# A change to a kernel

A Trainium2 kernel in raw Bass for eight cores. Each change is traced through the code before it is run; then its result is given, and at the end why.

## The inputs

From the reference program:

~~~python
D_MODEL = 2048
BATCH = 1
SEQ = 512
DEPTH = 1
CHUNK = 64
MEM_LEN = 256
D_MIX = D_MODEL
D_A = D_MIX // 2
D_B = D_MIX - D_A
A_HEADS = 8
A_HEAD_DIM = D_A // A_HEADS
SGU_BLOCK = 128
POOL_WINDOWS = (2, 4, 8, 16)
B_GROUPS = len(POOL_WINDOWS)
B_GROUP_DIM = D_B // B_GROUPS
D_IN = 2 * D_A + D_B
XATTN_HEADS = 4
XATTN_HEAD_DIM = D_MODEL // XATTN_HEADS
PEER_HEADS = 8
PEER_N_KEYS = 128
PEER_N_EXPERTS = PEER_N_KEYS * PEER_N_KEYS
PEER_TOPK = 16
PEER_D_KEY = 256
PEER_HALF = PEER_D_KEY // 2
PEER_TOKEN_BLOCK = 128
EPS = 1e-6
kernel_name = "hybrid_sgu_pool_peer_block"
_drawn_inputs = setup_inputs
def setup_inputs(seed: int = 0) -> dict:
    key = jax.random.key(seed)
    ks = jax.random.split(key, 24)
    f32 = jnp.float32
    D = D_MODEL
    def nrm(k, shape, scale):
        return jax.random.normal(k, shape, f32) * scale
    def gain(k, shape):
        return 1.0 + 0.05 * jax.random.normal(k, shape, f32)
    return {
        "x": nrm(ks[0], (BATCH, SEQ, D), 1.0),
        "mem": nrm(ks[1], (BATCH, MEM_LEN, D), 1.0),
        "g_mix": gain(ks[2], (DEPTH, D)),
        "w_in": nrm(ks[3], (DEPTH, D, D_IN), D ** -0.5),
        "sgu_ln_g": gain(ks[4], (DEPTH, D_A)),
        "sgu_ln_b": nrm(ks[5], (DEPTH, D_A), 0.02),
        "sgu_w": nrm(ks[6], (DEPTH, A_HEADS, SGU_BLOCK, SGU_BLOCK), 0.5 * SGU_BLOCK ** -0.5),
        "sgu_b": gain(ks[7], (DEPTH, A_HEADS, SGU_BLOCK)),
        "pool_w": nrm(ks[8], (DEPTH, B_GROUPS, B_GROUP_DIM, B_GROUP_DIM), B_GROUP_DIM ** -0.5),
        "pool_scale": 0.5 + 0.05 * jax.random.normal(ks[9], (DEPTH, D_B), f32),
        "w_out": nrm(ks[10], (DEPTH, D_MIX, D), D_MIX ** -0.5),
        "g_xattn": gain(ks[11], (DEPTH, D)),
        "g_mem": gain(ks[12], (DEPTH, D)),
        "xattn_w_q": nrm(ks[13], (DEPTH, D, D), D ** -0.5),
        "xattn_w_kv": nrm(ks[14], (DEPTH, D, 2 * D), D ** -0.5),
        "xattn_w_o": nrm(ks[15], (DEPTH, D, D), D ** -0.5),
        "g_peer": gain(ks[16], (DEPTH, D)),
        "peer_w_query": nrm(ks[17], (DEPTH, D, PEER_HEADS * PEER_D_KEY), D ** -0.5),
        "peer_sub_keys": nrm(ks[18], (DEPTH, PEER_HEADS, 2, PEER_N_KEYS, PEER_HALF), PEER_HALF ** -0.5),
        "peer_u": nrm(ks[19], (DEPTH, PEER_N_EXPERTS, D), D ** -0.5),
        "peer_v": nrm(ks[20], (DEPTH, PEER_N_EXPERTS, D), 0.7),
        "g_final": gain(ks[21], (D,)),
    }
def setup_inputs(seed=0):
    import zlib
    import numpy as np
    out = dict(_drawn_inputs(seed))
    spreads = {}
    factors = {'sgu_ln_b': 2.915, 'g_xattn': 2.706}
    for name, (base, spread) in spreads.items():
        noise = np.random.default_rng([zlib.crc32(name.encode()), seed]).standard_normal(out[name].shape)
        drawn = base * np.exp(spread * noise) if base else spread * noise
        out[name] = __import__('jax').numpy.asarray(drawn.astype(out[name].dtype))
    for name, factor in factors.items():
        out[name] = (out[name] * factor).astype(out[name].dtype)
    return out
~~~

## The kernel

This version passes the check below. Parts that the changes do not touch are left out, as marked.

~~~python
from contextlib import ExitStack
import concourse.bass as bass
from concourse import mybir
F32 = mybir.dt.float32
U32 = mybir.dt.uint32
ALU = mybir.AluOpType
ACT = mybir.ActivationFunctionType
AX = mybir.AxisListType.X
P = 128
D = 2048
KT = D // P
CORES = 8
SEQ = 512
TOK = SEQ // CORES
WIN = 2 * TOK
M = 256
MT = M // P
DA = 1024
NA = DA // P
XH = 4
HT = KT // XH
PH = 8
PAIRS = PH // 2
NK = 128
TOPK = 16
NE = NK * NK
TILES = PAIRS * TOPK
EPS = 1e-6
SCALE = float(D // XH) ** -0.5
LOWEST = -3.4e38
ONE = 16384
FOUR = 4
SETS = TILES // FOUR
HALF = TILES // 2
COLS = 512
BLOCK = 4
STAGES = (("v", 2, 4), ("pool", 2, 4), ("u", 2, 4), ("out", 4, 4), ("q", 4, 4), ("key", 16, 1),
          ("val", 4, 4), ("o", 4, 4), ("query", 4, 4))
FIRST, GROUPS, UNIT = {}, [], []
# ... lines 40 to 45 left out
N_UNITS = len(UNIT)
ENDS = {last: e for e, (_, _, last) in enumerate(GROUPS)}
FOLD0 = 4
RAW = 15
ZSLOTS = 3
GRAW = 7
SLOTS = ZSLOTS + GRAW + 1
TAIL = 4
C_GMIX, C_GX, C_GMEM, C_GPEER, C_PSC, C_LNG, C_LNB, C_IOTA = 0, 16, 32, 48, 64, 72, 80, 88
C_ID = 104
C_FOLD = C_ID + P
C_DUP = C_FOLD + TOK
C_ONE = C_DUP + P
N_CONST = C_ONE + P
R_WIN, R_OWN, R_N2, R_N3, R_LN, R_FIN = range(6)
def hybrid_block(nc, wts, x_win, mem_f, const, sgu_w, sgu_b, band, pool_w, keys, g_fin, peer_u, peer_v, out):
    KB = 1024
    base = [(nc.sbuf_base + 127) // 128 * 128]
    def region(nbytes):
        at_ = base[0]
        base[0] += (nbytes + 31) // 32 * 32
        return at_
    def at(name, shape, dt, offset):
        return nc.alloc_sbuf_tensor_at(name, shape, dt, offset=offset)
    r_raw = region(RAW * 8 * KB)
    w_raw = at("w_raw", [P, RAW, BLOCK, COLS], F32, r_raw)
    r_a = region(72 * KB)
    xg = at("xg", [P, KT, WIN], F32, r_a)
    x_fm = at("x_fm", [P, KT, WIN], F32, r_a + 8 * KB)
    x_sq = at("x_sq", [P, KT, WIN], F32, r_a + 16 * KB)
    v_tm = at("v_tm", [P, DA], F32, r_a + 24 * KB)
    xp = at("xp", [P, DA], F32, r_a + 28 * KB)
    poolw = at("poolw", [P, NA, 256], F32, r_a + 32 * KB)
    sguw = at("sguw", [P, NA, TOK], F32, r_a + 40 * KB)
    sgub = at("sgub", [P, NA, TOK], F32, r_a + 42 * KB)
    bands = at("bands", [P, 4, TOK], F32, r_a + 44 * KB)
    u_fm = at("u_fm", [P, NA, TOK], F32, r_a + 46 * KB)
    mixed = at("mixed", [P, NA, TOK], F32, r_a + 48 * KB)
    y_pool = at("y_pool", [P, NA, TOK], F32, r_a + 50 * KB)
    yb = at("yb", [P, NA, TOK], F32, r_a + 52 * KB)
    memt = at("memt", [P, MT, D], F32, r_a)
    z = at("z", [P, KT, XH, TOK], F32, r_a + 16 * KB)
    t_fm = at("t_fm", [P, KT, 2, TOK], F32, r_a + 32 * KB)
    mem_sq = at("mem_sq", [P, D], F32, r_a + 40 * KB)
    r_spread = at("r_spread", [P, MT, P], F32, r_a + 48 * KB)
    memf = at("memf", [P, KT, M], F32, r_a + 56 * KB)
    n3 = at("n3", [P, D], F32, r_a)
    res = at("res", [P, 2, COLS], F32, r_a)
    out_sq = at("out_sq", [P, 2, COLS], F32, r_a + 4 * KB)
    gfin = at("gfin", [P, 2, COLS], F32, r_a + 8 * KB)
    z_slots = [at(f"z_slot{n}", [P, D], F32, r_a + off * KB) for n, off in enumerate((16, 24, 48))]
    hgd = at("hgd", [P, KT, 2, TOK], F32, r_a + 32 * KB)
    keyf = at("keyf", [P, 2 * PH, NK], F32, r_a + 56 * KB)
    foldc = at("foldc", [P, PAIRS, TOPK, TOK], F32, r_a + 56 * KB)
    raw_slots = at("raw_slots", [P, GRAW, D], F32, r_raw)
    hgd_slot = at("hgd_slot", [P, D], F32, r_a + 32 * KB)
    oa = at("oa", [P, TILES, P], F32, r_raw + GRAW * 8 * KB)
    oat = at("oat", [P, TILES, P], F32, r_raw + (GRAW + 4) * 8 * KB)
    assert N_UNITS % RAW == 0
    slot = [t[:, :] for t in z_slots] + [raw_slots[:, n] for n in range(GRAW)] + [hgd_slot[:, :]]
    r_top = r_a + 40 * KB
    s_w = at("s_w", [P, 2, NK], F32, r_top)
    s_rest = at("s_rest", [P, 2, NK], F32, r_top + KB)
    cand = at("cand", [P, TOPK, TOPK], F32, r_top + 2 * KB)
    cand_rest = at("cand_rest", [P, TOPK * TOPK], F32, r_top + 3 * KB)
    match = at("match", [P, 2, TOPK, TOPK], F32, r_top + 4 * KB)
    qy = at("qy", [P, 2, 2, TOK], F32, r_top + 6 * KB)
    r_top += 7 * KB
    top_v = at("top_v", [P, 2, TOPK], F32, r_top)
    top_i = at("top_i", [P, 2, TOPK], U32, r_top + 128)
    top_f = at("top_f", [P, 2, TOPK], F32, r_top + 256)
    pos = at("pos", [P, TOPK], U32, r_top + 384)
    pos_ab = at("pos_ab", [P, 2, TOPK], U32, r_top + 448)
    pos_f = at("pos_f", [P, 2, TOPK], F32, r_top + 576)
    r_op = region(8 * KB)
    op = [at("op0", [P, KT, TOK], F32, r_op), at("op1", [P, KT, TOK], F32, r_op + 4 * KB)]
    g_row = at("g_row", [1, D], F32, r_op)
    ob_c2 = at("ob_c2", [P, TOPK, P], F32, r_op)
    h = at("h", [P, KT, TOK], F32, region(4 * KB))
    r_ysb = region(4 * KB)
    ysb = at("ysb", [P, 2, COLS], F32, r_ysb)
    ob = at("ob", [P, 2, FOUR, P], F32, r_ysb)
    r_prob = region(4 * KB)
    prob = at("prob", [P, 2, M], F32, r_prob)
    probT = at("probT", [P, 2, MT, P], F32, r_prob + 2 * KB)
    sq = at("sq", [P, 2, BLOCK, 2, TOK], F32, r_prob)
    dist = at("dist", [P, 2, FOUR, P], F32, r_prob)
    r_r = region(KB)
    r_row = at("r_row", [P, M], F32, r_r)
    tab = at("tab", [P, 2, P], F32, r_r)
    iota = at("iota", [P, P], F32, region(4 * P))
    pcol = at("pcol", [P, 2], F32, region(32))
    r_use = [r_a + 12 * KB]
    def by_use(name, dt=F32, sets=()):
        r_use[0] += 4 * TILES * (2 if sets else 1)
        assert r_use[0] <= r_a + 16 * KB
        return at(name, [P, *sets, TILES], dt, r_use[0] - 4 * TILES * (2 if sets else 1))
    own, both, other, below, twin, kept = [by_use(name) for name in ("own", "both", "other", "below", "twin", "kept")]
    token, expert, dropped, gone, second = [by_use(name) for name in ("token", "expert", "dropped", "gone", "second")]
    token_u, v_idx = by_use("token_u", U32), by_use("v_idx", U32)
    ab = by_use("ab", F32, (2,))
    nab = at("nab", [P, 2, TILES], F32, region(8 * TILES))
    more = at("more", [P, 2, FOUR, TOK], F32, r_prob)
    cst = at("cst", [P, N_CONST], F32, region(4 * N_CONST))
    rst = at("rst", [P, 8], F32, region(32))
    ln_st = at("ln_st", [P, 16], F32, region(64))
    soft = at("soft", [P, 4, 2], F32, region(32))
    best = at("best", [P, PAIRS, TOPK], F32, region(256))
    idx = at("idx", [P, PAIRS, TOPK], U32, region(256))
    gate = at("gate", [P, PAIRS, TOPK], F32, region(256))
    gsum = at("gsum", [P, 3, PAIRS], F32, region(64))
    dots = at("dots", [P, PAIRS, TOPK], F32, region(256))
    coef = at("coef", [P, PAIRS, TOPK], F32, region(256))
    mst = at("mst", [P, MT], F32, region(32))
    fsum = at("fsum", [P, 8], F32, region(32))
    assert base[0] <= nc.sbuf_usable_end, base[0]
    ident = cst[:, C_ID:C_ID + P]
    fold_m = cst[:, C_FOLD:C_FOLD + TOK]
    dup_m = cst[:, C_DUP:C_DUP + P]
    ones = cst[:, C_ONE:C_ONE + P]
    def gains(c, n, shape):
        a = cst[:, c:c + n].rearrange("p (k a) -> p k a", a=1)
        return a.to_broadcast(shape)
    ctx = ExitStack()
    with ctx:
        ps_g = [ctx.enter_context(nc.psum_tensor(f"ps_g{n}", [P, 512], F32)) for n in range(2)]
        ps_t = [ctx.enter_context(nc.psum_tensor(f"ps_t{n}", [P, 512], F32)) for n in range(2)]
        ps_x = [ctx.enter_context(nc.psum_tensor(f"ps_x{n}", [P, 512], F32)) for n in range(3)]
        ps_s = ctx.enter_context(nc.psum_tensor("ps_s", [P, 512], F32))
        def sem(name):
            return ctx.enter_context(nc.semaphore(name))
        w_landed = [sem(f"w_landed{n}") for n in range(RAW)]
        unit_done = sem("unit_done")
        y_ok = sem("y_ok")
        t_ok = sem("t_ok")
        cst_in, mix_in, memf_in, key_in, gfin_in, gfin_ps, gfin_ok = (
            sem("cst_in"), sem("mix_in"), sem("memf_in"), sem("key_in"), sem("gfin_in"), sem("gfin_ps"), sem("gfin_ok"))
        x_in = sem("x_in")
        xg_ok, xsq_ok, h_init = sem("xg_ok"), sem("xsq_ok"), sem("h_init")
        st_ps, ms_ok, rt_ok, r_ok = sem("st_ps"), sem("ms_ok"), sem("rt_ok"), sem("r_ok")
        v_norm, sgu_ps, sgu_y, band_ps, ypool_ok, pool_ps = (
            sem("v_norm"), sem("sgu_ps"), sem("sgu_y"), sem("band_ps"), sem("ypool_ok"), sem("pool_ps"))
        u_ok, mix_ok = sem("u_ok"), sem("mix_ok")
        h_ok, hg_ok, sq_ok, sq_ps = sem("h_ok"), sem("hg_ok"), sem("sq_ok"), sem("sq_ps")
        q_ok, val_ok = sem("q_ok"), sem("val_ok")
        memt_ps, memt_ok, msq_ok, spread_ok, mem_ps, row_ok = (
            sem("memt_ps"), sem("memt_ok"), sem("msq_ok"), sem("spread_ok"), sem("mem_ps"), sem("row_ok"))
        tk_ok = sem("tk_ok")
        sc_ps, mx_ok, ex_ok, pn_ok, pT_ps, pT_ok = (
            sem("sc_ps"), sem("mx_ok"), sem("ex_ok"), sem("pn_ok"), sem("pT_ps"), sem("pT_ok"))
        z_ps, z_ok = sem("z_ps"), sem("z_ok")
        qy_ok, qs_ps, qs_ok = sem("qy_ok"), sem("qs_ps"), sem("qs_ok")
        tm_ps, tm_ok = sem("tm_ps"), sem("tm_ok")
        top_ok, best_ok, idx_ok = sem("top_ok"), sem("best_ok"), sem("idx_ok")
        rows_in = [sem(f"rows_in{n}") for n in range(SLOTS)]
        dot_ok, gate_ok, gelu_ok, add_ok, fc_ok = (
            sem("dot_ok"), sem("gate_ok"), sem("gelu_ok"), sem("add_ok"), sem("fc_ok"))
        iota_ok, nab_ok, dist_ok, oa_ok1, ob_ok, at_ps, oat_ok, ob_used = (
            sem("iota_ok"), sem("nab_ok"), sem("dist_ok"), sem("oa_ok1"), sem("ob_ok"), sem("at_ps"), sem("oat_ok"), sem("ob_used"))
        tab_ok, lk_ps, lk_ok, vix_ok, gone_ok = sem("tab_ok"), sem("lk_ps"), sem("lk_ok"), sem("vix_ok"), sem("gone_ok")
        ob1_ok, cb_ok, cb_used, cd_ok, cd_used, c2_ps, c2_ok = (
            sem("ob1_ok"), sem("cb_ok"), sem("cb_used"), sem("cd_ok"), sem("cd_used"), sem("c2_ps"), sem("c2_ok"))
        fin_ps, fsq_ok, fss_ps, fg_ok, od_ok, oa_ok, o_st, o_st1 = (
            sem("fin_ps"), sem("fsq_ok"), sem("fss_ps"), sem("fg_ok"), sem("od_ok"), sem("oa_ok"), sem("o_st"), sem("o_st1"))
        chain = sem("chain")
        block = ctx.enter_context(nc.Block())
        L_MEM = FIRST["q"] + 3
        L_KEY = [FIRST["key"] + 8 * p + 7 for p in range(2)]
        L_O = FIRST["query"] - 1
        L_QY = [FIRST["query"] + 4 * i + 3 for i in range(PAIRS)]
        def folded(i):
            name, g, _ = GROUPS[FOLD0 + i]
            return {"u": (u_ok, g + 1), "out": (h_ok, g + 1), "q": (q_ok, g + 1), "key": (tk_ok, g + 1),
                    "val": (val_ok, g + 1), "o": (h_ok, 4 + g + 1), "query": (qy_ok, g + 1)}[name]
        @block.sync
        def _(sp):
            def load_unit(u):
                if u >= RAW:
                    sp.wait_ge(unit_done, u - RAW + 1)
                sp.dma_start(w_raw[:, u % RAW].rearrange("p k n -> p (k n)"), wts[u]).then_inc(w_landed[u % RAW], 16)
            sp.dma_start(cst[:, :], const).then_inc(cst_in, 16)
            sp.dma_start(x_fm[:, :, :], x_win).then_inc(x_in, 16)
            for u in range(N_UNITS):
                load_unit(u)
                if u == 8:
                    sp.dma_start(sguw[:, :, :], sgu_w).then_inc(mix_in, 16)
                    sp.dma_start(sgub[:, :, :], sgu_b).then_inc(mix_in, 16)
                    sp.dma_start(bands[:, :, :], band).then_inc(mix_in, 16)
                    sp.dma_start(poolw[:, :, :], pool_w).then_inc(mix_in, 16)
                if u == FIRST["out"] + 4:
                    sp.dma_start(memf[:, :, :], mem_f).then_inc(memf_in, 16)
                if u == FIRST["o"] + 8:
                    sp.wait_ge(sc_ps, 8)
                    sp.dma_start(keyf[:, :, :], keys).then_inc(key_in, 16)
            sp.wait_ge(unit_done, N_UNITS)
            sp.dma_start(g_row[:, :], g_fin).then_inc(gfin_in, 16)
            sp.wait_ge(od_ok, 1)
            sp.wait_ge(oa_ok, 1)
            sp.dma_start(out[:, 0:2 * COLS], res[0:TOK].rearrange("p b n -> p (b n)")).then_inc(o_st, 16)
            sp.wait_ge(o_st, 16)
            sp.wait_ge(o_st1, 16)
        @block.gpsimd
        def _(pool):
            def gather(n):
                j = n % TILES
                i, k = j // TOPK, j % TOPK
                if n < TILES:
                    pool.wait_ge(idx_ok, i + 1)
                else:
                    pool.wait_ge(vix_ok, j // HALF + 1)
                if n < ZSLOTS:
                    pool.wait_ge(unit_done, FIRST["o"])
                elif n < ZSLOTS + GRAW:
                    pool.wait_ge(unit_done, N_UNITS - RAW + n - ZSLOTS + 1)
                elif n < SLOTS:
                    pool.wait_ge(unit_done, N_UNITS)
                if n >= SLOTS:
                    done = n - SLOTS
                    if done < TILES:
                        pool.wait_ge(dot_ok, done + 1)
                    else:
                        pool.wait_ge(add_ok, done - TILES + 1)
                if n < TILES:
                    pool.indirect_dma_start(slot[n % SLOTS], None, peer_u,
                                            bass.IndirectOffsetOnAxis(ap=idx[:, i, k:k + 1], axis=0)
                                            ).then_inc(rows_in[n % SLOTS], 16)
                else:
                    pool.indirect_dma_start(slot[n % SLOTS], None, peer_v,
                                            bass.IndirectOffsetOnAxis(ap=v_idx[:, j:j + 1], axis=0),
                                            bounds_check=NE - 1, oob_is_err=False).then_inc(rows_in[n % SLOTS], 16)
            pool.wait_ge(x_in, 16)
            for c in range(4):
                c4 = slice(4 * c, 4 * c + 4)
                pool.tensor_tensor(x_sq[:, c4], x_fm[:, c4], x_fm[:, c4], ALU.mult).then_inc(xsq_ok, 1)
            pool.tensor_copy(h[:, :, :], x_fm[:, :, TOK:WIN]).then_inc(h_init, 1)
            for n in range(2 * TILES):
                gather(n)
        @block.scalar
        def _(act):
            def root(n, t):
                act.wait_ge(ms_ok, n)
                act.activation(t, t, ACT.Sqrt).then_inc(rt_ok, 1)
            def evacuate(e):
                name, g, last = GROUPS[e]
                act.wait_ge(unit_done, last + 1)
                src = ps_g[e % 2][:, :]
                cols = slice(g * COLS, (g + 1) * COLS)
                if name == "v":
                    act.wait_ge(r_ok, 1)
                    act.activation(v_tm[:, cols], src, ACT.Gelu, scale=rst[:, R_WIN:R_WIN + 1]).then_inc(y_ok, 1)
                    return
                if name == "pool":
                    act.activation(xp[:, cols], src, ACT.Copy, scale=rst[:, R_WIN:R_WIN + 1]).then_inc(y_ok, 1)
                    return
                if e - FOLD0 >= 2:
                    act.wait_ge(t_ok, e - FOLD0 - 1)
                if name == "u" and g == 0:
                    act.wait_ge(r_ok, 2)
                if name == "key" and g == 0:
                    act.wait_ge(r_ok, 3)
                r = {"u": R_OWN, "key": R_N2}.get(name)
                act.activation(ysb[:, e % 2], src, ACT.Copy,
                               scale=1.0 if r is None else rst[:, r:r + 1]).then_inc(y_ok, 1)
            def operand(e):
                name, g, _ = GROUPS[e]
                four = slice(BLOCK * g, BLOCK * g + BLOCK)
                act.wait_ge(t_ok, e - FOLD0 + 1)
                src = ps_t[e % 2][:, 0:BLOCK * TOK].rearrange("p (k t) -> p k t", t=TOK)
                if name == "q":
                    act.activation(op[0][:, four], src, ACT.Copy).then_inc(q_ok, 1)
                else:
                    act.activation(op[1][:, four], src, ACT.Copy).then_inc(val_ok, 1)
            def queries(i, e):
                act.wait_ge(t_ok, e - FOLD0 + 1)
                if i:
                    act.wait_ge(qs_ps, i)
                act.activation(qy[:, :, :, :], ps_t[e % 2][:, 0:BLOCK * TOK].rearrange("p (a s t) -> p s a t", a=2, s=2),
                               ACT.Copy).then_inc(qy_ok, 1)
            def query_scores(i):
                act.wait_ge(qs_ps, i + 1)
                if i == 0:
                    act.wait_ge(r_ok, 5)
                else:
                    act.wait_ge(top_ok, i)
                for a in range(2):
                    half = slice(a * TOK, (a + 1) * TOK)
                    act.activation(s_w[half].rearrange("p s n -> p (s n)"), ps_x[a][half, 0:2 * NK], ACT.Copy,
                                   scale=rst[half, R_N3:R_N3 + 1]).then_inc(qs_ok, 1)
            def gelu_u(g):
                act.wait_ge(t_ok, g + 1)
                act.activation(u_fm[:, BLOCK * g:BLOCK * g + BLOCK],
                               ps_t[g % 2][:, 0:BLOCK * TOK].rearrange("p (k t) -> p k t", t=TOK),
                               ACT.Gelu).then_inc(u_ok, 1)
            def memory_squares(m):
                act.wait_ge(memt_ok, 4 * m + 4)
                if m:
                    act.wait_ge(msq_ok, m)
                act.activation(mem_sq[:, :], memt[:, m], ACT.Square, accum_out=mst[:, m:m + 1]).then_inc(msq_ok, 1)
            def exps(p):
                act.wait_ge(mx_ok, p + 1)
                act.activation(prob[:, p], prob[:, p], ACT.Exp, bias=soft[:, 0, p:p + 1], scale=SCALE,
                               accum_out=soft[:, 1, p:p + 1]).then_inc(ex_ok, 1)
            def prob_copy(p):
                act.wait_ge(pT_ps, p + 1)
                act.activation(probT[:, p], ps_x[1][:, 0:M].rearrange("p (m c) -> p m c", m=MT), ACT.Copy).then_inc(pT_ok, 1)
            def token_major(c):
                act.wait_ge(tm_ps, c + 1)
                cols = slice(c * COLS, c * COLS + COLS)
                act.wait_ge(r_ok, 5)
                act.activation(n3[:, cols], ps_x[2][:, :], ACT.Copy, scale=rst[:, R_N3:R_N3 + 1]).then_inc(tm_ok, 1)
            act.wait_ge(cst_in, 16)
            for u in range(N_UNITS + TAIL):
                if u == 3:
                    root(1, rst[:, R_WIN:R_WIN + 1])
                if u in ENDS:
                    evacuate(ENDS[u])
                if u == 8:
                    root(2, ln_st[:, 13:14])
                if u - 1 in ENDS:
                    e = ENDS[u - 1]
                    if GROUPS[e][0] == "u":
                        gelu_u(GROUPS[e][1])
                    if GROUPS[e][0] in ("q", "val"):
                        operand(e)
                    if GROUPS[e][0] == "query":
                        queries(GROUPS[e][1], e)
                if u == FIRST["out"] + 18:
                    root(3, rst[:, R_N2:R_N2 + 1])
                if u == 16:
                    act.wait_ge(band_ps, 1)
                    act.activation(y_pool[:, :, :], ps_x[1][:, :].rearrange("p (k t) -> p k t", t=TOK),
                                   ACT.Copy).then_inc(ypool_ok, 1)
                for m in range(MT):
                    if u == L_MEM + 4 + 4 * m:
                        memory_squares(m)
                if u == L_MEM + 9:
                    root(4, mst[:, :])
                for p in range(2):
                    if u == L_KEY[p] + 2:
                        exps(p)
                    if u == L_KEY[p] + 3:
                        prob_copy(p)
                if u == L_O + 2:
                    root(5, rst[:, R_N3:R_N3 + 1])
                if 0 <= u - (L_O + 3) < 4:
                    token_major(u - (L_O + 3))
                if u - 2 in ENDS and GROUPS[ENDS[u - 2]][0] == "query":
                    query_scores(GROUPS[ENDS[u - 2]][1])
            def gelu_gate(i):
                act.wait_ge(best_ok, i + 1)
                act.activation(gate[:, i], best[:, i], ACT.Exp, bias=gsum[:, 0, i:i + 1],
                               accum_out=gsum[:, 1, i:i + 1]).then_inc(gate_ok, 1)
                act.wait_ge(dot_ok, TOPK * (i + 1))
                act.activation(coef[:, i], dots[:, i], ACT.Gelu).then_inc(gelu_ok, 1)
            def turned(s):
                act.wait_ge(at_ps, s + 1)
                act.activation(oat[:, FOUR * s:FOUR * s + FOUR], ps_t[s % 2][:, :].rearrange("p (n s) -> p n s", n=FOUR),
                               ACT.Copy).then_inc(oat_ok, 1)
            def one_hots(s):
                uses = range(FOUR * s, FOUR * s + FOUR)
                act.wait_ge(nab_ok, s // (SETS // PAIRS) + 1)
# ... lines 407 to 472 left out
        def _(dve):
            links = [0]
            def link(ins):
                links[0] += 1
                ins.then_inc(chain, 1)
                dve.wait_ge(chain, links[0])
            def mean(t, src, width):
                return dve.tensor_scalar(t, src, 1.0 / width, EPS, ALU.mult, ALU.add).then_inc(ms_ok, 1)
            def inverse(n, t):
                dve.wait_ge(rt_ok, n)
                dve.reciprocal(t, t).then_inc(r_ok, 1)
# ... lines 484 to 506 left out
            def keyed(e):
                _, n, _ = GROUPS[e]
                head, g = n // 4, n % 4
                if head == 2:
                    dve.wait_ge(sc_ps, g + 1)
                dve.wait_ge(t_ok, e - FOLD0 + 1)
                dve.tensor_tensor(t_fm[:, BLOCK * g:BLOCK * g + BLOCK, head % 2],
                                  ps_t[e % 2][:, 0:BLOCK * TOK].rearrange("p (k t) -> p k t", t=TOK),
                                  gains(C_GMEM + BLOCK * g, BLOCK, [P, BLOCK, TOK]), ALU.mult).then_inc(tk_ok, 1)
            def layernorm_stats():
                dve.wait_ge(y_ok, 2)
                dve.bn_stats(ln_st[:, 0:6], v_tm[:, 0:512])
                link(dve.bn_stats(ln_st[:, 6:12], v_tm[:, 512:1024]))
                link(dve.bn_aggr(ln_st[:, 12:14], ln_st[:, 0:12]))
                dve.tensor_scalar(ln_st[:, 13:14], ln_st[:, 13:14], EPS, None, ALU.add).then_inc(ms_ok, 1)
            def layernorm():
                dve.wait_ge(rt_ok, 2)
                link(dve.reciprocal(rst[:, R_LN:R_LN + 1], ln_st[:, 13:14]))
                dve.tensor_scalar(v_tm[:, :], v_tm[:, :], ln_st[:, 12:13], rst[:, R_LN:R_LN + 1],
                                  ALU.subtract, ALU.mult).then_inc(v_norm, 1)
            def gated():
                gained = [P, NA, TOK]
                dve.wait_ge(mix_in, 64)
                dve.wait_ge(sgu_ps, 1)
                link(dve.tensor_tensor(yb[:, :, :], ps_x[2][:, :].rearrange("p (k t) -> p k t", t=TOK),
                                       gains(C_LNB, NA, gained), ALU.mult))
                link(dve.tensor_tensor(yb[:, :, :], yb[:, :, :], sgub[:, :, :], ALU.add))
                dve.wait_ge(sgu_ps, 2)
                link(dve.tensor_tensor(mixed[:, :, :], ps_x[0][:, :].rearrange("p (k t) -> p k t", t=TOK),
                                       gains(C_LNG, NA, gained), ALU.mult))
                dve.tensor_tensor(mixed[:, :, :], mixed[:, :, :], yb[:, :, :], ALU.add).then_inc(sgu_y, 1)
            def maxima(p):
                dve.wait_ge(sc_ps, 4 * p + 4)
                dve.wait_ge(row_ok, 1)
                link(dve.tensor_tensor(prob[:, p], ps_s[:, M:2 * M], r_row[:, :], ALU.mult))
                link(dve.tensor_reduce(soft[:, 0, p:p + 1], prob[:, p], AX, ALU.max))
                dve.tensor_scalar(soft[:, 0, p:p + 1], soft[:, 0, p:p + 1], -SCALE, None, ALU.mult).then_inc(mx_ok, 1)
            def normalised(p):
                dve.wait_ge(ex_ok, p + 1)
                link(dve.reciprocal(soft[:, 2, p:p + 1], soft[:, 1, p:p + 1]))
                dve.scalar_tensor_tensor(prob[:, p], prob[:, p], soft[:, 2, p:p + 1], r_row[:, :],
                                         ALU.mult, ALU.mult).then_inc(pn_ok, 1)
            def attended(p, c):
                dve.wait_ge(z_ps, 4 * p + c + 1)
                dve.tensor_tensor(z[:, 4 * c:4 * c + 4, 2 * p:2 * p + 2],
                                  ps_x[(2 + c) % 3][:, :].rearrange("p (k a t) -> p k a t", k=4, a=2),
                                  cst[:, C_GMEM + 4 * c:C_GMEM + 4 * c + 4].rearrange("p (k a t) -> p k a t", a=1, t=1)
                                  .to_broadcast([P, 4, 2, TOK]), ALU.mult).then_inc(z_ok, 1)
# ... lines 555 to 569 left out
            def best_keys(i):
                dve.wait_ge(qs_ok, 2 * i + 2)
                top16([top_v[:, s] for s in range(2)], [top_i[:, s] for s in range(2)],
                      [s_w[:, s] for s in range(2)], [s_rest[:, s] for s in range(2)])
                dve.sem_inc(top_ok, 1)
            def best_pairs(i):
                dve.tensor_copy(top_f[:, :, :], top_i[:, :, :])
                link(dve.tensor_tensor(cand[:, :, :],
                                       top_v[:, 0].rearrange("p (a b) -> p a b", b=1).to_broadcast([P, TOPK, TOPK]),
                                       top_v[:, 1].rearrange("p (a b) -> p a b", a=1).to_broadcast([P, TOPK, TOPK]), ALU.add))
                flat = cand[:, :, :].rearrange("p a b -> p (a b)")
                top16([best[:, i]], [pos[:, :]], [flat], [cand_rest[:, :]])
                dve.tensor_scalar(gsum[:, 0, i:i + 1], best[:, i, 0:1], -1.0, None, ALU.mult).then_inc(best_ok, 1)
# ... lines 583 to 599 left out
            def numbers():
                for j in range(P // TOPK):
                    last = dve.tensor_scalar(iota[:, TOPK * j:TOPK * (j + 1)], cst[:, C_IOTA:C_IOTA + TOPK], float(TOPK * j), None, ALU.add)
                link(last)
                link(dve.scalar_tensor_tensor(dist[:, 0, 0], ident, 1.0, iota[:, :], ALU.mult, ALU.mult, accum_out=pcol[:, 0:1]))
                link(dve.tensor_scalar(pcol[:, 1:2], pcol[:, 0:1], float(ONE), None, ALU.add))
                link(dve.tensor_scalar(own[:, :], iota[:, 0:TILES], float(P), pcol[:, 1:2], ALU.mult, ALU.add))
                dve.tensor_scalar(below[:, :], own[:, :], -1.0, None, ALU.mult).then_inc(iota_ok, 1)
            def lookup(n):
                at_key = ps_x[n // FOUR % 3][:, n % FOUR * P:n % FOUR * P + P]
                dve.wait_ge(lk_ps, n // FOUR + 1)
                dve.scalar_tensor_tensor(at_key, iota[:, :], ab[:, 1, n:n + 1], at_key, ALU.is_equal, ALU.mult,
                                         accum_out=both[:, n:n + 1]).then_inc(lk_ok, 1)
# ... lines 613 to 627 left out
            dve.wait_ge(x_in, 16)
            for u in range(N_UNITS + TAIL):
                if u < 4:
                    dve.tensor_tensor(xg[:, 4 * u:4 * u + 4], x_fm[:, 4 * u:4 * u + 4],
# ... lines 632 to 668 left out
                    mean(mst[:, :], mst[:, :], D)
                    inverse(4, mst[:, :])
                    dve.wait_ge(r_ok, 4)
                    for m in range(MT):
                        ins = dve.tensor_scalar(r_spread[:, m], ones, mst[:, m:m + 1], None, ALU.mult)
                    ins.then_inc(spread_ok, 1)
                if u == L_MEM + 11:
                    dve.wait_ge(mem_ps, 1)
                    dve.tensor_copy(r_row[:, :], ps_x[0][:, 0:M]).then_inc(row_ok, 1)
                for p in range(2):
                    if u == L_KEY[p] + 2:
                        maxima(p)
                        normalised(p)
                    if 0 <= u - (L_KEY[p] + 4) < 4:
                        attended(p, u - (L_KEY[p] + 4))
                if u == L_O + 2:
                    dve.wait_ge(sq_ps, 8)
                    mean(rst[:, R_N3:R_N3 + 1], ps_s[:, 3:4], D)
                    inverse(5, rst[:, R_N3:R_N3 + 1])
                    numbers()
                for i in range(2):
                    if u == L_QY[i] + 2:
                        best_keys(i)
                        best_pairs(i)
                        expert_numbers(i)
            def coefficients(i):
                dve.wait_ge(gate_ok, i + 1)
                link(dve.reciprocal(gsum[:, 2, i:i + 1], gsum[:, 1, i:i + 1]))
                dve.wait_ge(gelu_ok, i + 1)
                link(dve.scalar_tensor_tensor(coef[:, i], coef[:, i], gsum[:, 2, i:i + 1], gate[:, i], ALU.mult, ALU.mult))
            def split(i):
                u = slice(TOPK * i, TOPK * (i + 1))
                dve.tensor_tensor(gone[:, u], coef[:, i], dropped[:, u], ALU.mult).then_inc(gone_ok, 1)
                dve.wait_ge(gone_ok, i + 1)
                link(dve.tensor_tensor(coef[:, i], coef[:, i], gone[:, u], ALU.subtract))
                link(dve.tensor_tensor(foldc[:, i], fold_m.rearrange("p (k t) -> p k t", k=1).to_broadcast([P, TOPK, TOK]),
                                       coef[:, i].rearrange("p (k t) -> p k t", t=1).to_broadcast([P, TOPK, TOK]),
                                       ALU.mult))
            def gone_sum(n):
                if n >= HALF + TOPK:
                    dve.wait_ge(cd_used, n - HALF - TOPK + 1)
                dve.tensor_scalar(ob_c2[:, n % TOPK], iota[:, :], ab[:, 1, n:n + 1], gone[:, n:n + 1],
                                  ALU.is_equal, ALU.mult).then_inc(cd_ok, 1)
            def seconds(s):
                dve.wait_ge(c2_ps, s + 1)
                uses = range(FOUR * s, FOUR * s + FOUR)
                for n in uses:
                    at_key = ps_x[s % 3][:, n % FOUR * P:n % FOUR * P + P]
                    ins = dve.scalar_tensor_tensor(at_key, iota[:, :], ab[:, 1, n:n + 1], at_key, ALU.is_equal, ALU.mult,
                                                   accum_out=second[:, n:n + 1])
                ins.then_inc(c2_ok, 1)
                dve.wait_ge(c2_ok, s + 1)
                for n in uses:
                    ins = dve.tensor_scalar(more[:, s % 2, n % FOUR], iota[:, 1:TOK + 1], twin[:, n:n + 1], second[:, n:n + 1],
                                            ALU.is_equal, ALU.mult)
                link(ins)
                i, k = FOUR * s // TOPK, FOUR * s % TOPK
                dve.tensor_tensor(foldc[:, i, k:k + FOUR], foldc[:, i, k:k + FOUR], more[:, s % 2], ALU.add).then_inc(fc_ok, 1)
            dve.wait_ge(tm_ok, 4)
            for n in range(TILES):
                i, k = n // TOPK, n % TOPK
                dve.wait_ge(rows_in[n % SLOTS], 16 * (n // SLOTS + 1))
                rows = slot[n % SLOTS]
                dve.scalar_tensor_tensor(rows, rows, 1.0, n3[:, :], ALU.mult, ALU.mult,
                                         accum_out=dots[:, i, k:k + 1]).then_inc(dot_ok, 1)
                if i and k == 12:
                    coefficients(i - 1)
                if 32 <= n < 43:
                    for m in range(3 * (n - 32), min(HALF, 3 * (n - 32) + 3)):
                        lookup(m)
                if n == 43:
                    twins(0)
                    split(0)
                if n == 45:
                    split(1)
                if 43 < n < 60:
                    lookup(HALF + 2 * (n - 44))
                    lookup(HALF + 2 * (n - 44) + 1)
                if n == 60:
                    twins(1)
                    split(2)
                if n in (3, 4, 5):
                    (best_keys, best_pairs, expert_numbers)[n - 3](2)
                if n in (9, 10, 11):
                    (best_keys, best_pairs, expert_numbers)[n - 9](3)
            for n in range(HALF, HALF + TOPK):
                gone_sum(n)
            coefficients(PAIRS - 1)
            split(PAIRS - 1)
            for n in range(HALF + TOPK, TILES):
                gone_sum(n)
            for s in range(SETS):
                seconds(s)
            dve.wait_ge(gfin_ok, 2)
            for b in range(2):
                dve.wait_ge(fsq_ok, b + 1)
                dve.tensor_tensor(res[:, b], ps_g[b][:, :], gfin[:, b], ALU.mult).then_inc(fg_ok, 1)
            dve.wait_ge(fss_ps, 1)
            mean(rst[:, R_FIN:R_FIN + 1], ps_x[0][:, 0:1], D)
            inverse(6, rst[:, R_FIN:R_FIN + 1])
            dve.wait_ge(r_ok, 6)
            dve.wait_ge(fg_ok, 2)
            dve.tensor_scalar(res[:, 0], res[:, 0], rst[:, R_FIN:R_FIN + 1], None, ALU.mult).then_inc(od_ok, 1)
        @block.tensor
        def _(pe):
            def unit(u):
                name, g, j, e = UNIT[u]
                bank, s = ps_g[e % 2], u % RAW
                last = u in ENDS
                if e >= 2 and j == 0:
                    pe.wait_ge(y_ok, e - 1)
                if name == "v" and g == 0:
                    pe.wait_ge(xg_ok, j + 1)
                if name == "out" and g == 0 and j in (0, 2):
                    pe.wait_ge(mix_ok, j // 2 + 1)
                if name == "q" and g == 0:
                    pe.wait_ge(hg_ok, j + 1)
                if name == "key" and g % 4 == 0:
                    pe.wait_ge(q_ok, g // 4 + 1)
                if name == "val" and g % 2 == 0:
                    pe.wait_ge(z_ok, 4 * (g // 2) + j + 1)
                if name == "o" and g == 0:
                    pe.wait_ge(val_ok, j + 1)
                if name == "query" and g == 0:
                    pe.wait_ge(hg_ok, 4 + j + 1)
                pe.wait_ge(w_landed[s], 16 * (u // RAW + 1))
                for n in range(BLOCK):
                    k = BLOCK * j + n
                    w = w_raw[:, s, n]
                    if name in ("v", "pool"):
                        ins = pe.matmul(bank[:, :], xg[:, k], w, start=j == 0 and n == 0, stop=last and n == BLOCK - 1)
                        continue
                    if name == "u":
                        a = xg[:, k, TOK:WIN]
                    elif name == "key":
                        a = op[0][:, BLOCK * (g // 4) + n]
                    elif name == "val":
                        a = z[:, k, g]
                    elif name == "query":
                        a = hgd[:, k, 0]
                    else:
                        a = op[0 if name == "out" else 1][:, k]
                    half = slice(n % 2 * TOK, n % 2 * TOK + TOK)
                    ins = pe.matmul(bank[half, :], a, w, start=j == 0 and n < 2, stop=last and n >= 2)
                ins.then_inc(unit_done, 1)
            def fold(e):
                i = e - FOLD0
                pe.wait_ge(y_ok, e + 1)
                if i >= 2:
                    pe.wait_ge(*folded(i - 2))
                for c in range(BLOCK):
                    ins = pe.matmul(ps_t[e % 2][:, c * TOK:(c + 1) * TOK], ysb[:, e % 2, c * P:(c + 1) * P], fold_m,
                                    start=True, stop=True)
                ins.then_inc(t_ok, 1)
            def square_sums(e):
                name, g, _ = GROUPS[e]
                n = g if name == "out" else 4 + g
                col = 2 if name == "out" else 3
                pe.wait_ge(sq_ok, n + 1)
                for k in range(BLOCK):
                    ins = pe.matmul(ps_s[:, col:col + 1], sq[:, n % 2, k].rearrange("p a t -> p (a t)"), ones[:, 0:1],
                                    start=g == 0 and k == 0, stop=g == 3 and k == BLOCK - 1)
                ins.then_inc(sq_ps, 1)
            def memory_transpose(c):
                if c == 0:
                    pe.wait_ge(memf_in, 16)
                    pe.wait_ge(mix_ok, 1)
                if c >= 3:
                    pe.wait_ge(memt_ok, c - 2)
                m = c // 4
                for n in range(4):
                    ins = pe.transpose(ps_x[c % 3][:, n * P:(n + 1) * P], memf[:, c % 4 * 4 + n, m * P:(m + 1) * P], ident)
                ins.then_inc(memt_ps, 1)
            def scores(p, c):
                pe.wait_ge(tk_ok, 8 * p + 4 + c + 1)
                for k in range(4 * c, 4 * c + 4):
                    ins = pe.matmul(ps_s[:, M:2 * M], t_fm[:, k].rearrange("p a t -> p (a t)"), memf[:, k],
                                    start=k == 0, stop=k == KT - 1)
                ins.then_inc(sc_ps, 1)
            def prob_transpose(p):
                pe.wait_ge(pn_ok, p + 1)
                for m in range(MT):
                    ins = pe.transpose(ps_x[1][:, m * P:(m + 1) * P], prob[:, p, m * P:(m + 1) * P], ident)
                ins.then_inc(pT_ps, 1)
            def attend(p, c):
                pe.wait_ge(pT_ok, p + 1)
                if c == 0 and p == 0:
                    pe.wait_ge(memt_ok, 8)
                if c == 3:
                    pe.wait_ge(z_ok, 4 * p + 1)
                for n in range(4):
                    k = 4 * c + n
                    for m in range(MT):
                        ins = pe.matmul(ps_x[(2 + c) % 3][:, n * P:(n + 1) * P], memt[:, m, k * P:(k + 1) * P], probT[:, p, m],
                                        start=m == 0, stop=m == MT - 1)
                ins.then_inc(z_ps, 1)
            def token_major(c):
                if c:
                    pe.wait_ge(tm_ok, c)
                for n in range(4):
                    k = 4 * c + n
                    ins = pe.transpose(ps_x[2][:, n * P:(n + 1) * P], hgd[:, k].rearrange("p a t -> p (a t)"), ident)
                ins.then_inc(tm_ps, 1)
            def key_scores(i):
                pe.wait_ge(qy_ok, i + 1)
                if i:
                    pe.wait_ge(qs_ok, 2 * i)
                else:
                    pe.wait_ge(key_in, 16)
                for a in range(2):
                    for s in range(2):
                        ins = pe.matmul(ps_x[a][:, s * NK:(s + 1) * NK], qy[:, s].rearrange("p a t -> p (a t)"),
                                        keyf[:, 2 * (2 * i + a) + s], start=True, stop=True)
                ins.then_inc(qs_ps, 1)
            pe.wait_ge(cst_in, 16)
            for u in range(N_UNITS + TAIL):
                if u < N_UNITS:
                    unit(u)
                if u == 2:
                    pe.wait_ge(xsq_ok, 4)
                    for k in range(KT):
                        ins = pe.matmul(ps_s[:, 0:1], x_sq[:, k], ones[:, 0:1], start=k == 0, stop=k == KT - 1)
                    ins.then_inc(st_ps, 1)
                if u == 4:
                    pe.wait_ge(r_ok, 1)
                    pe.matmul(ps_s[:, 1:2], dup_m, rst[:, R_WIN:R_WIN + 1], start=True, stop=True).then_inc(st_ps, 1)
                if u - 1 in ENDS and ENDS[u - 1] >= FOLD0:
                    fold(ENDS[u - 1])
                if u - 2 in ENDS and GROUPS[ENDS[u - 2]][0] in ("out", "o"):
                    square_sums(ENDS[u - 2])
                if u == 11:
                    pe.wait_ge(mix_in, 64)
                    pe.matmul(ps_x[2][:, :], ones, sguw[:, :, :].rearrange("p k t -> p (k t)"),
                              start=True, stop=True).then_inc(sgu_ps, 1)
                    pe.wait_ge(v_norm, 1)
                    for k in range(NA):
                        ins = pe.matmul(ps_x[0][:, k * TOK:(k + 1) * TOK], v_tm[:, k * P:(k + 1) * P], sguw[:, k],
                                        start=True, stop=True)
                    ins.then_inc(sgu_ps, 1)
                if u == 16:
                    pe.wait_ge(y_ok, 4)
                    for k in range(NA):
                        ins = pe.matmul(ps_x[1][:, k * TOK:(k + 1) * TOK], xp[:, k * P:(k + 1) * P], bands[:, k // 2],
                                        start=True, stop=True)
                    ins.then_inc(band_ps, 1)
                if u == 17:
                    pe.wait_ge(ypool_ok, 1)
                    pe.wait_ge(sgu_y, 1)
                    for k in range(NA):
                        for c in range(2):
                            ins = pe.matmul(ps_x[2][:, k * TOK:(k + 1) * TOK],
# ... lines 920 to 968 left out
            def lookups(s):
                if s >= 3:
                    pe.wait_ge(lk_ok, FOUR * (s - 2))
                for n in range(FOUR * s, FOUR * s + FOUR):
                    ins = pe.matmul(ps_x[s % 3][:, n % FOUR * P:n % FOUR * P + P], oat[:, n], tab[:, 0], start=True, stop=True)
                ins.then_inc(lk_ps, 1)
            def gone_table(i):
                for n in range(TOPK * i, TOPK * (i + 1)):
                    if n < HALF:
                        pe.wait_ge(cb_ok, n + 1)
                        b, used = ob[:, n // FOUR % 2, n % FOUR], cb_used
                    else:
                        pe.wait_ge(cd_ok, n - HALF + 1)
                        b, used = ob_c2[:, n % TOPK], cd_used
                    pe.matmul(ps_t[0][:, 0:P], oa[:, n], b, start=n == 0, stop=n == TILES - 1).then_inc(used, 1)
            def second_lookups(s):
                if s >= 3:
                    pe.wait_ge(c2_ok, s - 2)
                for n in range(FOUR * s, FOUR * s + FOUR):
                    ins = pe.matmul(ps_x[s % 3][:, n % FOUR * P:n % FOUR * P + P], oat[:, n], tab[:, 1], start=True, stop=True)
                ins.then_inc(c2_ps, 1)
# ... lines 990 to 1026 left out
def kernel(x, mem, g_mix, w_in, sgu_ln_g, sgu_ln_b, sgu_w, sgu_b, pool_w, pool_scale, w_out,
# ... lines 1028 to 1032 left out
    def arr(a):
        return np.asarray(a)
    def units(w):
        k, n = w.shape[0] // (BLOCK * P), w.shape[1] // COLS
        return w.reshape(k, BLOCK, P, n, COLS).transpose(3, 0, 2, 1, 4).reshape(n * k, P, BLOCK * COLS)
    def cols(v):
        return v.reshape(-1, P).T
    w_i, w_kv, w_o = arr(w_in)[0], arr(xattn_w_kv)[0], arr(w_out)[0]
    w = np.empty((N_UNITS, P, BLOCK * COLS), np.float32)
    w[FIRST["v"]:FIRST["pool"]] = units(w_i[:, DA:2 * DA])
    w[FIRST["pool"]:FIRST["u"]] = units(w_i[:, 2 * DA:])
    w[FIRST["u"]:FIRST["out"]] = units(w_i[:, :DA])
    w[FIRST["out"]:FIRST["q"]] = units(np.concatenate([w_o[DA:], w_o[:DA]], axis=0))
# ... lines 1046 to 1097 left out
    ins = [nc.dram_tensor(name, maps[0][name].shape, F32, kind="ExternalInput").ap() for name in order]
    out = nc.dram_tensor("out", (TOK, D), F32, kind="ExternalOutput").ap()
# ... lines 1100 to 1103 left out
~~~

## The check

Each version is built for the chip and then run in the instruction-level simulator with its race detector on. The run must end, and the outputs must be finite and agree with the reference within bounds. A version can fail by a data race, a semaphore race, a deadlock, NaN or inf, wrong values, a read of memory that it has not written, or a refusal by the build. The simulator fills memory that was never written with NaN and refuses most reads of bytes that still belong to an earlier tile.

## Change 1, to the kernel above

~~~diff
--- before.py
+++ after.py
@@ -174,7 +174,7 @@
         ps_s = ctx.enter_context(nc.psum_tensor("ps_s", [P, 512], F32))
         def sem(name):
             return ctx.enter_context(nc.semaphore(name))
-        w_landed = [sem(f"w_landed{n}") for n in range(RAW)]
+        w_landed = [[sem(f"w_landed{by}_{n}") for n in range(RAW)] for by in ("sp", "pool")]
         unit_done = sem("unit_done")
         y_ok = sem("y_ok")
         t_ok = sem("t_ok")
@@ -222,11 +222,12 @@
             def load_unit(u):
                 if u >= RAW:
                     sp.wait_ge(unit_done, u - RAW + 1)
-                sp.dma_start(w_raw[:, u % RAW].rearrange("p k n -> p (k n)"), wts[u]).then_inc(w_landed[u % RAW], 16)
+                sp.dma_start(w_raw[:, u % RAW].rearrange("p k n -> p (k n)"), wts[u]).then_inc(w_landed[0][u % RAW], 16)
             sp.dma_start(cst[:, :], const).then_inc(cst_in, 16)
             sp.dma_start(x_fm[:, :, :], x_win).then_inc(x_in, 16)
             for u in range(N_UNITS):
-                load_unit(u)
+                if u % 2 == 0:
+                    load_unit(u)
                 if u == 8:
                     sp.dma_start(sguw[:, :, :], sgu_w).then_inc(mix_in, 16)
                     sp.dma_start(sgub[:, :, :], sgu_b).then_inc(mix_in, 16)
@@ -273,11 +274,20 @@
                     pool.indirect_dma_start(slot[n % SLOTS], None, peer_v,
                                             bass.IndirectOffsetOnAxis(ap=v_idx[:, j:j + 1], axis=0),
                                             bounds_check=NE - 1, oob_is_err=False).then_inc(rows_in[n % SLOTS], 16)
+            def load_unit(u):
+                if u >= RAW:
+                    pool.wait_ge(unit_done, u - RAW + 1)
+                pool.dma_start(w_raw[:, u % RAW].rearrange("p k n -> p (k n)"), wts[u]).then_inc(w_landed[1][u % RAW], 16)
+            for u in range(1, RAW, 2):
+                load_unit(u)
             pool.wait_ge(x_in, 16)
             for c in range(4):
                 c4 = slice(4 * c, 4 * c + 4)
                 pool.tensor_tensor(x_sq[:, c4], x_fm[:, c4], x_fm[:, c4], ALU.mult).then_inc(xsq_ok, 1)
             pool.tensor_copy(h[:, :, :], x_fm[:, :, TOK:WIN]).then_inc(h_init, 1)
+            for u in range(RAW, N_UNITS):
+                if u % 2:
+                    load_unit(u)
             for n in range(2 * TILES):
                 gather(n)
         @block.scalar
@@ -791,7 +801,7 @@
                     pe.wait_ge(val_ok, j + 1)
                 if name == "query" and g == 0:
                     pe.wait_ge(hg_ok, 4 + j + 1)
-                pe.wait_ge(w_landed[s], 16 * (u // RAW + 1))
+                pe.wait_ge(w_landed[u % 2][s], 16 * (u // RAW // 2 + 1))
                 for n in range(BLOCK):
                     k = BLOCK * j + n
                     w = w_raw[:, s, n]
~~~

### Trace

1. The diff, in order.
 - The `w_landed` list becomes two lists of `RAW` = 15 semaphores, named `w_landedsp_n` and `w_landedpool_n`.
 - The SP `load_unit` increments `w_landed[0][u % RAW]`.
 - The SP loop issues only even units; the side loads at `u == 8`, `FIRST["out"] + 4` and `FIRST["o"] + 8` stay.
 - The Pool stream gains its own `load_unit` on `w_landed[1][u % RAW]`. It issues units 1, 3, ..., 13 before the `x_in` wait, and odd units from 15 up between the copy into `h` and the gathers.
 - PE `unit` waits on `w_landed[u % 2][s]` for `16 * (u // RAW // 2 + 1)`.

2. Unit count. From `STAGES`, the products are v 8, pool 8, u 8, then out, q, key, val, o and query 16 each: 24 + 96 = 120. This agrees with `assert N_UNITS % RAW == 0`. The `FIRST` values are v 0, pool 8, u 16, out 24, q 40, key 56, val 72, o 88, query 104. SP issues 0, 2, ..., 118. Pool issues 1 to 13, then 15 to 119. Unit 14 is even and belongs to SP. Every unit is loaded exactly once.

3. Does the PE threshold match the increments? Since 15 is odd, a slot's parity alternates from trip to trip.
 - Slot 0 holds units 0, 15, 30, 45, ..., 105. SP loads 0, 30, 60, 90, on trips 0, 2, 4, 6; the thresholds are 16, 32, 48, 64, against the first, second, third and fourth increments of `w_landed[0][0]`. Pool loads 15, 45, 75, 105, on trips 1, 3, 5, 7; `u // RAW // 2 + 1` is 1, 2, 3, 4. Both fit.
 - Slot 1 holds unit 1 (Pool, trip 0, threshold 16), 16 (SP, trip 1, 16), 31 (Pool, trip 2, 32).
 - Slot 14 ends with unit 119: Pool, trip 7, threshold 64. Pool's units there are 29, 59, 89, 119, so four increments.
 Thresholds and counts agree at both ends and in the middle.

4. Can two loads be in flight on one semaphore, so that partial increments meet a wait early? The Trainium skill's DMA page warns that a shared semaphore can fill from a later transfer. On `w_landed[1][0]`, unit 45 follows unit 15. Unit 45 is issued after `unit_done >= 31`, so unit 30 is done on PE; PE reached it only after unit 15's wait had been met. Hence unit 15's full 16 had arrived. Only one transfer per semaphore is outstanding, and each semaphore has increments from one issuing engine.

5. Could the second engine overwrite a slot still being read or still being written? Unit 15 on Pool into slot 0, last filled by SP's unit 0, waits `unit_done >= 1`. The increment rides on the last matmul of unit 0, and matmuls complete in program order as the skill states for TensorE, so all four reads are over. The landing of unit 0 was awaited before them. Unit 30 on SP waits `unit_done >= 16`, which covers unit 15. Unit 119 waits 105, covering unit 104. `unit_done` is incremented by PE alone, once per unit. Write-after-read and write-after-write are both ordered across the queues.

6. First fills: units 1 to 13 on Pool have no wait. Slots 1, 3, ..., 13 lie in `w_raw`, bytes `r_raw` to `r_raw + 120 KB`. The aliases there are `raw_slots`, `oa` and `oat`, used late. Nothing earlier on the printed lines writes those bytes, and PE reads each only after its own wait.

7. Can Pool's new position in the order deadlock? Start: seven issues without a wait, then `x_in`, which SP's second DMA supplies independently of Pool. Then `xsq_ok` reaches 4 and PE at `u == 2` passes. `h_init` is also given before the first waiting load. Then unit 15 needs `unit_done` 1, unit 17 needs 3, and so on. PE unit u needs loads up to u, and the load of u needs only unit u − 15. Every edge goes back to a smaller unit, so no cycle arises from the loads alone.

8. SP can stall at `sc_ps >= 8` after unit 96. PE's scores come from the key stage, units 56 to 71 plus a few trips for fold and tail, long before a PE wait on unit 98. The odd loads, now on Pool, no longer stand behind that wait in SP's queue. SP's later even loads sit behind it exactly where they sat, so it stays satisfiable.

9. Gathers now follow the load of unit 119, which waits `unit_done >= 105`. Does anything PE needs before unit 105 come from a gather? The `peer_u` rows are read by the DVE loop over `TILES`, after its unit loop, and the `peer_v` rows by PE, after its own. Gather 0 waits `idx_ok >= 1`, whose number work is placed at `L_QY[0] + 2` = 109. `expert_numbers` is left out, but that position is already past 105. The added delay holds back nothing that the loads depend on.

10. Do gathers into `raw_slots` still come after the new Pool writes there? Gather n = 3 waits `unit_done >= 106`; w_raw slot 0 was last filled by unit 105, which was landed and consumed. Gather 9 waits 112, and slot 6 had unit 111. Gather 10 into `hgd_slot` waits 120. The PE completion closes each, without relying on Pool queue order, which the skill says would not suffice. Each raw slot is 8 KB in both `raw_slots` and `w_raw` ([BLOCK, COLS] = 2048 floats), so the indices line up.

11. Side loads on SP: `u == 8`, 28 and 96 are all even, and their ifs are outside the new parity test. The `memf` load at 28 is preceded by SP's own wait `unit_done >= 14`; its bytes, `r_a + 56 KB` to 72 KB, have no earlier tenant among the printed allocations. The `keyf` guard is unchanged. `g_row` still waits for 120.

12. Legality. A plain fp32 DMA from DRAM to SBUF on the Pool queue, with no transpose and no cast, is allowed. Both sides are [128, 2048]; the last dim is contiguous. Rows are 8 KB, 128 partitions, so descriptors are few: at most eight weight loads outstanding against the eleven 128-row gathers the stream already issued. Semaphores: the printed list comes to about 115, and 15 more makes 130, below the 256 on the core, of which some are reserved. No SBUF is added.

13. Neighbours on Pool: `x_sq` and `h` computations do not touch `w_raw`. `pool.wait_ge(x_in, 16)` still stands before the first `x_fm` read. The old name `w_landed[s]` has no printed use left.

14. Forecast. The riskiest new access is Pool's fill of a slot that SP filled last; it closes on `pool.wait_ge(unit_done, u - RAW + 1)`, and the count closes on `u // RAW // 2 + 1` because 15 is odd. No fault was found, so the version should pass.

Verdict before the run: it passes the check (chance of passing: 95 in 100).

### Result

The version passed the check. It also gave the right result on a Trainium2 chip.

## Why change 1 passed

A near version deadlocked:

~~~text
DeadlockException: Deadlock detected!
simulate(): machine quiescent with 24 timeline(s) still parked — deadlock:
  Core 0: PE waits for PL, PL waits for PE.
  Core 0: PE is stuck at I-2887 (Matmult, kernel.py:809): w_landedpool_0 (Sem115) is 0 and must be >= 16. PL I-313 (DMACopy, kernel.py:280) would add 16, but comes 7 instructions after I-299, where PL is stuck; 2 more instructions would add to it.
  Core 0: PL is stuck at I-299 (DMACopy, kernel.py:280): unit_done (Sem130) is 15 and must be >= 17. PE I-2890 (Matmult, kernel.py:809) would add 1, but comes 3 instructions after I-2887, where PE is stuck; 104 more instructions would add to it.
[cut]
~~~

From that version to this one:

~~~diff
--- before.py
+++ after.py
@@ -286,5 +286,5 @@
                 pool.tensor_tensor(x_sq[:, c4], x_fm[:, c4], x_fm[:, c4], ALU.mult).then_inc(xsq_ok, 1)
             pool.tensor_copy(h[:, :, :], x_fm[:, :, TOK:WIN]).then_inc(h_init, 1)
-            for u in range(RAW + RAW % 2, N_UNITS):
+            for u in range(RAW, N_UNITS):
                 if u % 2:
                     load_unit(u)
~~~

The place that could most easily break is the first odd unit after the unguarded loads. `RAW` is 15, an odd number, so unit 15 is odd and belongs to Pool. It refills slot 0, and PE waits for it on `w_landed[1][0]` at `16 * (15 // 15 // 2 + 1)` = 16. The line `for u in range(RAW, N_UNITS)` with `if u % 2` issues it, after `unit_done >= 1`.

The near version starts at `RAW + RAW % 2` = 16, so its first odd unit is 17 and unit 15 is never loaded. The message shows this. PE is stuck with `w_landedpool_0` at 0, needing 16, and `unit_done` is 15, so units 0 to 14 are done and unit 15 is next. Pool is stuck at `unit_done` >= 17, which is unit 31's wait, 31 - 15 + 1. The increment seven loads later is unit 45's, the next odd unit of slot 0; two more, units 75 and 105, would follow.

The rule comes from the code: every unit PE waits for must be issued by one queue, and a refill's own wait on `unit_done` names only the unit 15 earlier. In the passing version SP's even units and Pool's 1 to 13 and 15 to 119 cover all 120. Each slot alternates owner per trip, which makes `u // RAW // 2 + 1` count its increments.

The trace in hindsight. The forecast was right. Steps 2 and 3 decided it: step 2 lists Pool's units as 1 to 13 and then 15 to 119 with every unit loaded once, and step 3 recounts slot 0's four increments per semaphore. Step 7 gives the acyclic dependence on unit u - 15. Step 9 leaned on `expert_numbers`, which is left out, but used only its call position at 109. Step 12 gave an approximate semaphore count over the printed list; the pass settles that the build accepts the semaphores and the seven early Pool DMAs, and the reported right result on the chip covers the same version.

To carry over. When a ring of loads is split between two queues by parity, check at the ring's length, especially an odd one, that the first refill is issued by exactly one queue and that each per-queue semaphore's threshold counts only that queue's trips.
